# A change to a kernel

A Trainium2 kernel in raw Bass. Each change is traced through the code before it is run; then its result is given, and at the end why.

## The inputs

From the reference program:

~~~python
D_MODEL = 1024
BATCH = 1
SEQ = 512
DEPTH = 1
HEAD_DIM = 64
N_FOX_HEADS = 8
N_DIL_HEADS = 8
FOX_WIDTH = N_FOX_HEADS * HEAD_DIM
DIL_WIDTH = N_DIL_HEADS * HEAD_DIM
MIX_WIDTH = FOX_WIDTH + DIL_WIDTH
IN_WIDTH = 3 * FOX_WIDTH + N_FOX_HEADS + 3 * DIL_WIDTH
DILATION_PATTERNS = ((128, 1), (512, 4), (2048, 16))
Q_BLOCK = 128
RMS_EPS = 1e-6
NEG_INF = -1e30
PEER_HEADS = 8
PEER_NKEYS = 128
PEER_EXPERTS = PEER_NKEYS * PEER_NKEYS
PEER_TOPK = 16
PEER_QDIM = 256
PEER_HALF = PEER_QDIM // 2
PEER_CHUNK = 128
N_RET_HEADS = 8
RET_HEAD_DIM = D_MODEL // N_RET_HEADS
RET_WIDTH = N_RET_HEADS * RET_HEAD_DIM
RET_CHUNK = 128
ROPE_BASE = 10000.0
CONV_WIDTH = D_MODEL
CONV_GROUPS = 8
CONV_K = 3
FFN_HIDDEN = -(-8 * D_MODEL // (3 * 256)) * 256
EPS = 1e-6
N_MOD = 6
IN_SPLITS = [RET_WIDTH, RET_WIDTH, RET_WIDTH, RET_WIDTH,
             CONV_WIDTH, CONV_WIDTH, CONV_WIDTH,
             D_MODEL, D_MODEL]
IN_COLS = sum(IN_SPLITS)
_drawn_inputs = setup_inputs
def setup_inputs(seed=0):
    out = dict(first_inputs(seed))
    for name, value in second_inputs(seed + 1).items():
        if name != "x":
            out[name + "_2"] = value
    return out
def setup_inputs(seed=0):
    import zlib
    import numpy as np
    out = dict(_drawn_inputs(seed))
    spreads = {}
    factors = {'b_forget': 23.696,
     'ada_b_2': 3.128,
     'norm_mix_g_2': 8.0,
     'ret_w_out_2': 2.751,
     'norm_ffn_g_2': 64.0,
     'final_norm_g_2': 7.828}
    for name, (base, spread) in spreads.items():
        noise = np.random.default_rng([zlib.crc32(name.encode()), seed]).standard_normal(out[name].shape)
        drawn = base * np.exp(spread * noise) if base else spread * noise
        out[name] = __import__('jax').numpy.asarray(drawn.astype(out[name].dtype))
    for name, factor in factors.items():
        out[name] = (out[name] * factor).astype(out[name].dtype)
    return out
~~~

## The kernel

This version passes the check below. Parts that the changes do not touch are left out, as marked.

~~~python
from contextlib import ExitStack
import numpy as np
import concourse.bass as bass
from concourse import mybir
F32 = mybir.dt.float32
F32R = mybir.dt.float32r
BF16 = mybir.dt.bfloat16
F16 = mybir.dt.float16
I32 = mybir.dt.int32
U32 = mybir.dt.uint32
ALU = mybir.AluOpType
ACT = mybir.ActivationFunctionType
AX = mybir.AxisListType
T = 512
ND = 384
FAR = 1e30
LOWEST = -3.0e38
EPS = 1e-6
GATE_SCALE = 16384.0
NRAW = 6
LATE = 12
# ... lines 22 to 40 left out
    def wait_ge(self, sem, value):
        if self.past.get(sem.num, 0) < value:
            self.past[sem.num] = value
            self.e.wait_ge(sem, value)
# ... lines 45 to 50 left out
class Feed:
    def __init__(self):
        self.load, self.high, self.low, self.unit, self.done = 0, 0, 0, 0, 0
# ... lines 54 to 57 left out
    def room(self, i):
        return apart(i) or before(i) < self.done
# ... lines 60 to 119 left out
def timeline():
    feed, side, spare = Feed(), Beside(), Beside()
    def group(u, name="tile"):
        yield from feed.next_unit()
        for k in range(8):
            yield (name, u, k)
            if k == 7:
                feed.done = u + 1
            yield from side.tick()
            yield from spare.tick()
    def abreast(us, name="tile"):
# ... lines 131 to 135 left out
        feed.done = us[-1] + 1
    def rms_add(r, k, half=None):
# ... lines 138 to 146 left out
    def norm_rows(n, half, *rows):
        for k in rows:
# ... lines 149 to 152 left out
    def out_in_halves(us, name, r, n):
# ... lines 154 to 162 left out
        for i, u in enumerate(us):
            for k in range(8):
                yield ("tile_half", u, k, 1)
            feed.done = u + 1
# ... lines 167 to 173 left out
    def in_halves(us, r, n):
        feed.unit = us[-1] + 1
        for half in range(2):
# ... lines 177 to 184 left out
        feed.done = us[-1] + 1
# ... lines 186 to 196 left out
    yield ("table", 2)
# ... lines 198 to 217 left out
    feed.done = 2
# ... lines 219 to 261 left out
        at = {}
# ... lines 263 to 284 left out
    def modulate(first, last, lag, pace):
        for n in range(first, last + lag):
            if n < last:
                yield ("mod_load", n)
            if n - lag >= first:
                yield ("mod_part", n - lag)
# ... lines 291 to 307 left out
    feed.done = U_OUT + 3
# ... lines 309 to 315 left out
    def dots():
        for s in range(3):
            yield ("gather", s)
        for s in range(128 - LATE):
            if s + 3 < 128 - LATE:
                yield ("gather", s + 3)
            yield ("dot", s)
            yield 2.85
        yield ("dots_end", 0)
    dot = dots()
    def some(n):
        while n > 0:
            piece = next(dot, None)
# ... lines 329 to 333 left out
    def routed(tb):
# ... lines 335 to 341 left out
        yield ("gate", tb)
# ... lines 343 to 355 left out
    def route():
# ... lines 357 to 363 left out
        yield ("sparse_index",)
# ... lines 365 to 367 left out
    def follow(hp):
# ... lines 369 to 371 left out
        if hp > 1:
            yield ("token", hp - 2)
# ... lines 374 to 385 left out
    yield ("token", 0)
    yield ("key", 2)
    yield ("query", 4)
    yield ("token", 1)
    yield ("key", 3)
    yield ("token", 2)
# ... lines 392 to 397 left out
    def background():
        yield from routes
        yield from spare.rest()
        yield ("mod_end", 0)
# ... lines 402 to 404 left out
        yield ("gate_turn", 0)
        yield 3.0
        more, due, dots_due = iter(()), 0.0, 0.0
        for n in range(98):
            if n in (0, 32):
                more, due = route_more(n // 32 + 1), 0.0
            if n in (30, 62):
                for piece in more:
                    yield piece
                yield ("gate_turn", n // 32 + 1)
            if n % 2 and n > 2:
                yield ("grid", n - 3)
                yield ("grid", n - 2)
# ... lines 418 to 420 left out
            if 0 <= n - 1 < 96:
                yield ("weigh", n - 1)
# ... lines 423 to 435 left out
    for i in range(128):
# ... lines 437 to 440 left out
        if i == 0:
            yield ("key", 15)
            yield ("token", 14)
            yield ("token", 15)
# ... lines 445 to 447 left out
        yield ("hidden", i)
        if i in (1, 2):
            yield ("rows", i - 1)
        if i == 126:
            yield from activate(0)
            yield from activate(1)
            yield ("active_low", 0)
    def prepare():
        yield ("angle",)
        yield 8
        for s in range(2):
            for part in range(3):
                yield ("rotation", s, part)
                yield 8
        yield ("rotation_end",)
    def axpys():
        for s in range(LATE + 128):
            if s + 5 < LATE + 128:
                yield ("gather_v", s + 5)
            if s < LATE:
                yield ("dot_late", s)
            else:
                yield ("axpy", s - LATE)
            if s == LATE - 1:
                yield ("dots_end", 1)
# ... lines 473 to 477 left out
    yield ("active_low", 1)
    side.start(axpys())
    for i in range(124):
        yield from feed.next_unit()
        for d in range(8):
            yield ("tile", U_V + i, d)
            if d == 7:
                feed.done = U_V + i + 1
            if i > 3:
                yield from side.tick()
        yield from activate(i + 3)
        yield ("active_low", i + 2)
        if i == 123:
            yield ("active_low", 126)
            yield from activate(127)
            yield ("active_low", 127)
    yield from side.rest()
    for i in range(124, 128):
        yield from feed.next_unit()
    for d in range(8):
        for i in range(124, 128):
# ... lines 499 to 511 stand in the diff
    yield ("ones2", 0)
    yield ("ones2", 1)
    yield ("first_ones",)
    yield ("warm", 6, 0)
    for half in range(2):
# ... lines 517 to 520 left out
    def project(h):
        u = U_RET + 4 * h
        if h == 0:
            yield from in_halves([u, u + 1, u + 2], 4, 2)
            yield ("r_copy", h)
            yield ("rope", h, 0)
            yield from group(u + 3)
            yield ("rope", h, 1)
        else:
            yield from group(u)
            yield ("rope", h, 0)
            yield from group(u + 1)
            yield ("rope", h, 1)
# ... lines 534 to 536 left out
        yield ("r_turn", h)
# ... lines 538 to 576 left out
    for m in range(8):
# ... lines 578 to 580 left out
        if m == 2:
            yield ("mod_end", 1)
        if m < 2:
            yield ("first_norm", m)
# ... lines 585 to 622 left out
    for m in range(7):
        for k in range(NF):
# ... lines 625 to 627 left out
            if n % 8 == 7:
                feed.done = U_DOWN + n // 8 + 1
# ... lines 630 to 633 left out
    yield ("table", 1)
    for half in range(2):
# ... lines 636 to 656 left out
def build_program(nc, x, wts, ut, vt, skt, small, cst, dmat, augd, pos, adat, crow, un, out):
    ctx = ExitStack()
    with ctx:
        base = -(-nc.sbuf_base // 64) * 64
        F = 106
        def sem(name):
            return ctx.enter_context(nc.semaphore(name))
        def at(name, kb, shape, dt):
            return nc.alloc_sbuf_tensor_at(name, shape, dt, offset=base + int(kb * 1024))
# ... lines 666 to 671 left out
        ident = at("ident", 56, [128, 128], F32)
        iota = at("iota", 56.5, [128, 128], F32)
        ones = at("ones", 57, [128, 128], F32)
        sm = at("sm", 57.75, [128, 121], F32)
        eps = at("eps", 58.25, [128, 1], F32)
# ... lines 677 to 682 stand in the diff
        SI = at("SI", 59, [128, 128], U32)
        HS = at("HS", 59.5, [128, 128], F32)
        XH = at("XH", 60, [128, 8, T], F32R)
        XL = at("XL", 76, [128, 8, T], F32R)
        TB = [at(f"T{i}", 92 + 2 * i, [128, T], F32) for i in range(7)]
        P = [ctx.enter_context(nc.psum_tensor(f"P{i}", [128, T], F32)) for i in range(8)]
        G1, G2, GF, GM, GN, GE = (sm[:, 8 * i:8 * i + 8] for i in range(6))
        ADB, CW, BF = sm[:, 48:96], sm[:, 96:120], sm[0:8, 120:121]
        SH_M, GT_M, SH_F, GT_F = mod[:, 0:8], mod[:, 16:24], mod[:, 24:32], mod[:, 40:48]
        XIN = at("XIN", F, [128, 8, T], F32)
        XG = at("XG", F + 16, [128, 8, T], F32R)
        XGL = [at(f"XGL{i}", F + (32, 34, 44, 46, 80, 82, 84, 86)[i], [128, T], F32R) for i in range(8)]
# ... lines 695 to 704 left out
        MH = at("MH", F + 16, [128, 8, T], F32R)
        ML = at("ML", F + 32, [128, 8, T], F32R)
        QK = [[at(f"QK{g}{i}", F + 48 + 16 * g + 4 * i, [128, 2, T], F32R) for i in range(4)] for g in range(2)]
        VV = [[at(f"VV{g}{i}", F + 80 + 4 * g + 2 * i, [128, 4, 128], F32R) for i in range(2)] for g in range(2)]
        hT = at("hT", F, [128, 8, T], F32)
# ... lines 710 to 736 left out
        GTL = [at(f"GTL{i}", F + (82.25, 79)[i], [128, 128], F32) for i in range(2)]
# ... lines 738 to 744 left out
        OM = [at(f"OM{i}", 96 + 2 * i, [128, 2, 2, 128, 2], F16) for i in range(2)]
        GS = [at(f"GS{i}", F + 16 + 8 * i, [128, 128, 16], F32) for i in range(2)]
        dg = nc.dram_tensor("gdram", [24, 128, 128, 16], F32, kind="Internal").ap()
        dh = nc.dram_tensor("hdram", [32, 128, 4, ND], F32, kind="Internal").ap()
        GI = [at(f"GI{i}", F + (16, 49)[i], [128, 24, 128], F32) for i in range(2)]
# ... lines 750 to 756 stand in the diff
        SIN = at("SIN", F + 92, [128, T], F32)
        PI = at("PI", F + 84, [128, T], I32)
        VR = [[at(f"VR{i}{j}", F + 16 + 4 * i + 2 * j, [128, 4, 128], F32R) for j in range(2)] for i in range(2)]
        RU = [at(f"RU{i}", F + 24 + 2 * i, [128, T], F32) for i in range(2)]
        RW = at("RW", F + 28, [128, T], F32)
        RQ = at("RQ", F + 30, [128, T], F32)
        RH = at("RH", F + 32, [128, 8, T], F32R)
        RL = at("RL", F + 48, [128, 8, T], F32R)
        QR = [[at(f"QR{i}{j}", F + 64 + 8 * i + 2 * j, [128, T], F32R) for j in range(4)] for i in range(2)]
# ... lines 766 to 773 left out
        CH = at("CH", F + 64, [128, 8, T], F32R)
        CL = at("CL", F + 80, [128, 8, T], F32R)
# ... lines 776 to 804 left out
        s_const, s_sq, s_sum, s_ones = sem("s_const"), sem("s_sq"), sem("s_sum"), sem("s_ones")
# ... lines 806 to 820 left out
        s_pairs, s_gsub, s_gexp, s_gate = sem("s_pairs"), sem("s_gsub"), sem("s_gexp"), sem("s_gate")
        s_gt, s_it, s_gtv = sem("s_gt"), sem("s_it"), sem("s_gtv")
        s_oml = sem("s_oml")
        s_hot, s_om, s_grid, s_gs, s_gelu = sem("s_hot"), sem("s_om"), sem("s_grid"), sem("s_gs"), sem("s_gelu")
        s_act, s_ah, s_al = sem("s_act"), sem("s_ah"), sem("s_al")
# ... lines 826 to 831 stand in the diff
        s_ones2, s_root1, s_r1 = sem("s_onesr"), sem("s_root1"), sem("s_r1")
        s_rope, s_qrh, s_qrl, s_rcopy = sem("s_rope"), sem("s_qrh"), sem("s_qrl"), sem("s_rcopy")
        s_rt, s_rcen, s_vrh, s_vrl, s_silu = sem("s_rt"), sem("s_rcen"), sem("s_vrh"), sem("s_vrl"), sem("s_silu")
        s_rsc, s_rdm, s_srh, s_srl = sem("s_rsc"), sem("s_rdm"), sem("s_srh"), sem("s_srl")
        s_rval, s_rsq, s_rg, s_rones = sem("s_rval"), sem("s_rsq"), sem("s_rg"), sem("s_rones")
# ... lines 837 to 847 left out
        def score_bank(n):
            return P[(2, 3, 7)[n % 3] if n < 56 else (7, 3)[n % 2]]
        def qkv_home(g, j):
            return (2, 3, 6)[j] if g == 0 else (3 * g + j) % 2
        def square_slot(k):
# ... lines 853 to 860 stand in the diff
        nth_root = (1, 2, 4, 5, 3)
        root_of = (0, 1, 4, 2)
        nth_row = (0, 8, 16, 32)
        half_p = first_halves(("ones", "down_end", "tile_half"))
        half_v = first_halves(("sum", "root", "norm", "norm_low", "mixed", "remixed", "added", "stored"))
# ... lines 866 to 915 left out
        def _(e):
# ... lines 917 to 965 left out
            def again():
                s.wait_ge(s_ml, 16)
                for j in range(4):
                    s.wait_ge(d_x[j], 16)
                    e.dma_start(hT[:, 2 * j:2 * j + 2, :], xt[:, 2 * j:2 * j + 2, :]).then_inc(d_x[j], 16)
# ... lines 971 to 974 left out
            def hidden(i):
# ... lines 976 to 982 left out
            def grid(n):
# ... lines 984 to 1006 left out
            def mod_load(n):
# ... lines 1008 to 1023 left out
            def r_turn(h):
# ... lines 1025 to 1029 left out
            def stored(q, half):
# ... lines 1031 to 1035 left out
                e.dma_start(ot[:, w, cols(half)], hT[:, w, cols(half)]).then_inc(d_x[2 * q + half], 16)
# ... lines 1037 to 1039 left out
            work = {f.__name__: f for f in (
                begin, begin_more, begin_rest, load, slopes, positions, forget, again, subkeys, hidden, grid, fetch,
                angle, mod_load, r_turn, stored, store_end)}
# ... lines 1043 to 1046 left out
        def _(e):
            p = Port(e)
            def product(bank, u, c, H, L, start, stop):
                wh, wl = wh_of(u), wl_of(u)
                w = slice(c * 128, c * 128 + 128)
                e.matmul(bank, wh[:, w], H, start=start, stop=False)
                e.matmul(bank, wh[:, w], L, start=False, stop=False)
                return e.matmul(bank, wl[:, w], H, start=False, stop=stop)
# ... lines 1055 to 1164 left out
            def tile(u, k):
                if k == 0 or U_OUT <= u < U_OUT + 3:
                    p.wait_ge(low_sem(u), LOW_COUNT[u])
                H, L, last = XH[:, k, :], XL[:, k, :], 7
                first = k == 0
                if u < 4:
                    bank = qkv_bank(u)
                    H, L = XG[:, k, :], XGL[k][:, :]
# ... lines 1173 to 1176 left out
                elif u < U_WQ:
                    bank = out_bank(u)
                    H, L = MH[:, k, :], ML[:, k, :]
# ... lines 1180 to 1185 left out
                elif u < U_V:
                    bank = u_bank(u)
                    H, L = H[:, 0:ND], L[:, 0:ND]
# ... lines 1189 to 1202 left out
                elif u < U_MIX:
                    bank, kind = gate_bank(u)
                    if kind == 1:
                        H, L = RH[:, k, :], RL[:, k, :]
                        p.wait_ge(s_rl, k + 1)
                    elif kind == 3:
                        H, L = CH[:, k, :], CL[:, k, :]
# ... lines 1210 to 1217 left out
                t = product(out_, u, k, H, L, first, k == last)
                if k == last:
                    t.then_inc(s_used, 1)
            def tile_half(u, k, half):
# ... lines 1222 to 1224 left out
                H, L = XH[:, k, w], XL[:, k, w]
                if u < U_WQ:
                    bank = out_bank(u)
                    H, L = MH[:, k, w], ML[:, k, w]
# ... lines 1229 to 1245 left out
                t = product(P[bank][:, w], u, k, H, L, k == 0, k == 7)
# ... lines 1247 to 1250 left out
            def ones_(r, j, half):
                p.wait_ge(s_const, 1)
                w = cols(half)
                done = s_half_p if half == 0 else s_ones
                bank = P[ones_bank[r]]
                if j == 0:
# ... lines 1257 to 1265 left out
                    e.matmul(bank[:, w], ones[:, :], square_slot(0)[:, w], start=True, stop=False).then_inc(done, 1)
                else:
                    wait_square(p, r, 7, half)
                    e.matmul(bank[:, w], ones[:, :], square_slot(7)[:, w], start=False, stop=True).then_inc(done, 1)
            def v_turn(g, t):
                p.wait_ge(s_vcopy, g + 1)
                p.wait_ge(s_const, 2)
# ... lines 1273 to 1324 left out
            def token(hp):
# ... lines 1326 to 1333 left out
            def rows(half):
                p.wait_ge(s_sc, 16 + half)
                p.wait_ge(s_qpl, 16 + half)
                for i, part in ((6, XH), (7, XL)):
# ... lines 1338 to 1343 left out
            def gate_turn(tb):
# ... lines 1345 to 1353 left out
            def grid(n):
# ... lines 1355 to 1370 left out
            def warm(n, bank):
                p.wait_ge(s_const, 1)
                if bank == 0:
                    p.wait_ge(s_h, 9)
                for _ in range(n):
                    e.matmul(P[bank][:, 0:128], ones[:, :], ones[:, :], start=True, stop=True)
            def ones2(half):
                w = cols(half)
# ... lines 1379 to 1392 stand in the diff
                p.wait_ge(s_rcopy, h + 1)
                if h:
                    p.wait_ge(s_rcen, h)
                transposes(P[7], TB[0], 4).then_inc(s_rt, 1)
            def r_scores(h, kb):
# ... lines 1398 to 1428 left out
            def down(m, k, u, c, half):
# ... lines 1430 to 1441 left out
                H, L = ffn_part(k)
                t = product(P[bank][:, w], u, c, H[:, w], L[:, w], k == 0, k == NF - 1)
# ... lines 1444 to 1450 left out
            work = {f.__name__: f for f in (
                tile, tile_half, v_turn, scores, turn, values, key, token, rows, rows_turn, gate_turn, grid, warm, ones2, first_ones,
                r_turn, r_scores, r_values, r_root, down)}
# ... lines 1454 to 1458 left out
        def _(e):
# ... lines 1460 to 1464 left out
            def tt(dst, a, b, op):
                return e.tensor_tensor(dst, a, b, op)
            def stt(dst, a, scalar, b, op0, op1):
                return e.scalar_tensor_tensor(out=dst, in0=a, scalar=scalar, in1=b, op0=op0, op1=op1)
            def constants():
                e.memset(ones[:, :], 1.0)
                e.memset(eps[:, :], EPS)
                e.memset(eps2[:, :], EPS * EPS).then_inc(s_const, 1)
# ... lines 1473 to 1499 left out
                    v.wait_ge(s_half_a, half_a["root", r, 0])
                else:
                    v.wait_ge(s_root, nth_root[r])
                e.reciprocal(RR[r][:, w], RT[r][:, w]).then_inc(s_half_v if half == 0 else s_factor, 1)
            def norm(n, k, half):
# ... lines 1505 to 1517 stand in the diff
                stt(t, src[:, k, w], gain[:, k:k + 1], factor[:, w], ALU.mult,
                    ALU.mult).then_inc(s_half_v if half == 0 else s_t, 1)
            def norm_low(n, k, half):
                w = cols(half)
                if half == 0:
                    v.wait_ge(s_half_a, half_a["norm", n, k, 0])
# ... lines 1524 to 1530 stand in the diff
                    shift = (SH_M, SH_F)[n - 2]
                    stt(XL[:, k, w], t, shift[:, k:k + 1], H, ALU.add, ALU.subtract).then_inc(done, 1)
            def masks():
                v.wait_ge(d_masks, 16)
                e.tensor_copy(ident[:, :], CS[:, 0:128])
                e.tensor_copy(iota[:, :], CS[:, 128:256])
                e.tensor_copy(invf[:, :], CS[:, 1792:1793]).then_inc(s_const, 1)
# ... lines 1538 to 1567 left out
            def qk_split(g, j):
                q = QK[g % 2]
                bank = P[qkv_home(g, j)]
                for half in range(2):
                    src = bank[64 * half:64 * half + 64, :]
                    H, L = q[2 * j][0:64, half, :], q[2 * j + 1][0:64, half, :]
                    v.wait_ge(s_qkh, 4 * g + 2 * j + half + 1)
                    if j == 0:
                        stt(L, src, -0.125, H.bitcast(F32), ALU.mult, ALU.subtract).then_inc(s_qkl, 1)
                    else:
                        tt(L, src, H.bitcast(F32), ALU.subtract).then_inc(s_qkl, 1)
            def v_turn(g, t):
                src = P[4 + t % 2][:, :].rearrange("p (b c) -> p b c", b=4)
                H, L = VV[g % 2]
                v.wait_ge(s_vh, g + 1)
                tt(L[:, :, :], src, H[:, :, :].bitcast(F32), ALU.subtract).then_inc(s_tr[t % 2], 1)
            def soft(n, g, h, qb):
# ... lines 1585 to 1587 left out
                v.wait_ge(s_const, 3 if dilated(g) else 4)
                mask = MDB if dilated(g) else MCB
                bank = score_bank(n)[:, 0:kw]
                e.tensor_tensor_reduce(out=bank, in0=bank, in1=mask[:, (3 - qb) * 128:T], scale=1.0, scalar=3.0e38,
                                       op0=ALU.add, op1=ALU.min, accum_out=st[:, c:c + 1]).then_inc(s_min, 1)
            def normal(n, g, h, qb):
# ... lines 1594 to 1597 left out
                if dilated(g):
                    v.wait_ge(s_const, 4)
                    step(e.tensor_tensor_reduce(out=p_[:, 0:kw], in0=p_[:, 0:kw], in1=CNT[:, (3 - qb) * 128:T],
                                                scale=1.0, scalar=0.0, op0=ALU.mult, op1=ALU.add,
# ... lines 1602 to 1616 left out
            def values(g, h, t, tv):
                rows = slice(64 * h, 64 * h + 64)
                v.wait_ge(s_mh, 2 * g + h + 1)
                tt(ML[rows, place(g), :], P[6][rows, :], MH[rows, place(g), :].bitcast(F32),
                   ALU.subtract).then_inc(s_ml, 1)
            def mixed(m, half):
# ... lines 1623 to 1628 left out
                tt(hT[:, m, w], P[m % 4][:, w], hT[:, m, w], ALU.add).then_inc(s_half_v if half == 0 else s_h, 1)
# ... lines 1630 to 1671 left out
            def gate(tb):
# ... lines 1673 to 1723 left out
            def rows(half):
# ... lines 1725 to 1727 left out
            def sparse_index():
# ... lines 1729 to 1732 left out
            def dot(n):
# ... lines 1734 to 1736 left out
                e.tensor_tensor_reduce(out=b[:, :], in0=b[:, :], in1=XT[:, :], scale=1.0, scalar=0.0, op0=ALU.mult,
                                       op1=ALU.add, accum_out=HS[:, n:n + 1]).then_inc(s_rows, 1)
            def dot_late(r):
                b, n = GV[r % 6], 128 - LATE + r
                v.wait_ge(d_row[r % 6], 16 * row_count_v(r))
                e.tensor_tensor_reduce(out=b[:, :], in0=b[:, :], in1=XT[:, :], scale=1.0, scalar=0.0, op0=ALU.mult,
                                       op1=ALU.add, accum_out=HS[:, n:n + 1]).then_inc(s_rows, 1)
            def dots_end(part):
# ... lines 1745 to 1747 left out
            def axpy(n):
# ... lines 1749 to 1755 left out
            def gate_turn(tb):
# ... lines 1757 to 1780 left out
            def weigh(n):
# ... lines 1782 to 1796 left out
                tt(t.rearrange("p (g t) -> p g t", g=24), HI[g % 2][:, j, :].rearrange("p (g t) -> p g t", g=24),
                   GI[n % 2][:, :, o:o + 16], ALU.mult).then_inc(s_act, 1)
            def active_low(i):
                t = TB[2 + i % 3][:, 0:ND]
                v.wait_ge(s_ah, i + 1)
# ... lines 1802 to 1812 stand in the diff
                own()
                if part == 0:
                    step(e.tensor_scalar(qn[:, :], ang[:, :], float(1.0 / (2 * np.pi)), shift, ALU.mult,
                                         ALU.add).then_inc(s_v, 1))
                    own()
# ... lines 1818 to 1820 left out
                elif part == 1:
                    step(stt(dst[:, :], qn[:, :], -6.28125, ang[:, :], ALU.mult, ALU.add).then_inc(s_v, 1))
                    own()
                    step(stt(dst[:, :], qn[:, :], -float(np.float32(0.0019350051879882812)), dst[:, :], ALU.mult,
                             ALU.add).then_inc(s_v, 1))
                else:
                    step(stt(dst[:, :], qn[:, :], -float(rest), dst[:, :], ALU.mult, ALU.add).then_inc(s_v, 1))
                    own()
                    if shift:
                        step(e.tensor_scalar(dst[:, :], dst[:, :], float(np.pi / 2), None, ALU.add).then_inc(s_v, 1))
                        own()
                    e.tensor_scalar(dst[:, :], dst[:, :], float(np.float32(3.1415925)), float(np.float32(-3.1415925)),
                                    ALU.min, ALU.max).then_inc(s_arg, 1)
            def rotation_end():
# ... lines 1835 to 1837 left out
            def mod_part(n):
                if n >= NM:
# ... lines 1840 to 1844 left out
                    e.tensor_tensor_reduce(out=a[:, :], in0=a[:, :], in1=cb[:, 512 * half:512 * half + 512], scale=1.0,
                                           scalar=0.0, op0=ALU.mult, op1=ALU.add,
                                           accum_out=MP[:, at_:at_ + 1]).then_inc(s_msum, 1)
            def mod_end(i):
# ... lines 1849 to 1858 left out
                if i == 0:
                    own()
                    step(tt(gmod[:, g], gmod[:, g], GF, ALU.mult).then_inc(s_v, 1))
                last["gmod", i] = step.n
            def second(d):
                v.wait_ge(s_y, d + 1)
                tt(hT[:, d, :], P[d][:, :], hT[:, d, :], ALU.add).then_inc(s_h, 1)
            def sum2(i, k):
                acc = square_slot2(i, 0)
                v.wait_ge(s_sq2[i], k + 1)
                if k > 1:
                    v.wait_ge(s_sum2[i], k - 1)
                tt(acc[:, :], acc[:, :], square_slot2(i, k)[:, :], ALU.add).then_inc(s_sum2[i], 1)
            def first_norm(half):
# ... lines 1873 to 1875 left out
            def rope(h, j):
# ... lines 1877 to 1889 left out
                H, L = QR[h % 2][2 * j], QR[h % 2][2 * j + 1]
                tt(L[:, :], u[:, :], H[:, :].bitcast(F32), ALU.subtract).then_inc(s_qrl, 1)
            def r_turn(h):
# ... lines 1893 to 1903 left out
                H, L = VR[h % 2]
                v.wait_ge(s_vrh, h + 1)
                tt(L[:, :, :], u4, H[:, :, :].bitcast(F32), ALU.subtract).then_inc(s_vrl, 1)
# ... lines 1907 to 1920 left out
            def r_first(k):
                v.wait_ge(s_r1, 2)
                step(stt(hT[:, k, :], hT[:, k, :], GF[:, k:k + 1], R1[:, :], ALU.mult, ALU.mult).then_inc(s_v, 1))
# ... lines 1924 to 1977 left out
            def merged(m):
                v.wait_ge(s_xh, 24 + m + 1)
                v.wait_ge(s_mg, m + 1)
                tt(XL[:, m, :], MG[:, m, :], XH[:, m, :].bitcast(F32), ALU.subtract).then_inc(s_xl, 1)
            def remixed(m, half):
# ... lines 1983 to 1989 left out
                stt(hT[:, m, w], P[m % 4][:, w], GT_M[:, m:m + 1], hT[:, m, w], ALU.mult,
                    ALU.add).then_inc(s_half_v if half == 0 else s_h, 1)
            def ffn_up(m):
                g = TB[m % 5]
                H, L = ffn_part(m)
# ... lines 1995 to 1998 left out
                tt(L, g[:, :], H.bitcast(F32), ALU.subtract).then_inc(s_fl, 1)
            def added(m, half):
# ... lines 2001 to 2009 left out
                stt(hT[:, m, w], P[bank][:, w], GT_F[:, m:m + 1], hT[:, m, w], ALU.mult,
                    ALU.add).then_inc(s_half_v if half == 0 else s_h, 1)
            def stored(q, half):
                w = cols(half)
                wait_factor(v, 3, half)
                v.wait_ge(s_gain, 8 + half if q else 4)
                rows = hT[:, 4 * q:4 * q + 4, w]
                tt(rows, rows, RR[3][:, w].unsqueeze(1).to_broadcast([128, 4, T // 2]),
                   ALU.mult).then_inc(s_half_v if half == 0 else s_h, 1)
# ... lines 2019 to 2025 stand in the diff
            for name, *a in timeline():
                if name in work:
                    work[name](*a)
        @block.scalar
        def _(e):
            c = Port(e)
            def copy(dst, src):
                return e.activation(dst, src, ACT.Copy)
            def high(i):
                c.wait_ge(d_w[i % NRAW], 16 * (i // NRAW + 1))
                wait_room(c, i)
                copy(wh_of(i)[:, :], RAW[i % NRAW][:, :]).then_inc(s_high, 1)
            def gained(k):
                c.wait_ge(d_x[k // 2], 16)
                c.wait_ge(d_small, 16)
                e.activation(XG[:, k, :], XIN[:, k, :], ACT.Copy, scale=G1[:, k:k + 1]).then_inc(s_xg, 1)
            def near():
                c.wait_ge(d_masks, 16)
                c.wait_ge(s_t, 8)
                copy(MDB[:, :], CS[:, 768:1280]).then_inc(s_const, 1)
            def counts():
                copy(CNT[:, :], CS[:, 256:768])
                copy(MCB[:, :], CS[:, 1280:1792]).then_inc(s_const, 1)
            def square(r, k, half):
# ... lines 2050 to 2058 left out
                src = XIN if r == 0 else hT
                e.activation(square_slot(k)[:, w], src[:, k, w], ACT.Square).then_inc(s_half_a if half == 0 else s_sq, 1)
            def root(r, half):
# ... lines 2062 to 2065 left out
                else:
# ... lines 2067 to 2070 left out
                    src, least = P[ones_bank[r]], eps
                c.wait_ge(s_const, 1)
                e.activation(RT[r][:, w], src[:, w], ACT.Sqrt, bias=least[:, 0:1],
                             scale=1.0 / 1024).then_inc(s_half_a if half == 0 else s_root, 1)
            def gain(k, half):
# ... lines 2076 to 2080 left out
                e.activation(hT[:, k, w], hT[:, k, w], ACT.Copy, scale=GE[:, k:k + 1]).then_inc(s_gain, 1)
            def table(n):
                c.wait_ge(s_const, 1)
                e.activation(early[:, n:n + 1], eps[:, 0:1], ACT.Sqrt)
            def norm(n, k, half):
                w = cols(half)
                if half == 0:
                    c.wait_ge(s_half_v, half_v["norm", n, k, 0])
                else:
                    c.wait_ge(s_t, 8 * n + k + 1)
                done = s_half_a if half == 0 else s_xh
                if n == 0:
# ... lines 2093 to 2102 stand in the diff
                    e.activation(CA[1][:, :], CA[1][:, :], ACT.Exp).then_inc(s_fox_a, 1)
                    c.wait_ge(s_fox_a, 1)
                    e.activation(CA[2][:, :], CA[1][:, :], ACT.Ln, bias=1.0).then_inc(s_fox_a, 1)
                elif part == 1:
                    c.wait_ge(s_fox_v, 6)
                    copy(CR[0][:, :], CA[0][:, :]).then_inc(s_fox_a, 1)
            def qk_split(g, j):
# ... lines 2110 to 2116 left out
                else:
                    c.wait_ge(s_const, 2)
                for half in range(2):
                    H, src = QK[g % 2][2 * j][0:64, half, :], bank[64 * half:64 * half + 64, :]
                    if j == 0:
                        e.activation(H, src, ACT.Copy, scale=-0.125).then_inc(s_qkh, 1)
                    else:
                        copy(H, src).then_inc(s_qkh, 1)
            def v_copy(g):
# ... lines 2126 to 2131 left out
                copy(TB[6 - g % 2][:, :], P[qkv_home(g, 2)][:, :]).then_inc(s_vcopy, 1)
            def v_turn(g, t):
# ... lines 2134 to 2136 left out
                copy(VV[g % 2][0][:, :, :], P[4 + t % 2][:, :].rearrange("p (b c) -> p b c", b=4)).then_inc(s_vh, 1)
            def soft(n, g, h, qb):
# ... lines 2139 to 2143 left out
                dst, src = TB[n % 5][:, 0:kw], score_bank(n)[:, 0:kw]
                if dilated(g):
                    e.activation(dst, src, ACT.Exp, bias=st[:, j:j + 1], scale=-1.0).then_inc(s_exp, 1)
                else:
                    e.activation(dst, src, ACT.Exp, bias=st[:, j:j + 1], scale=-1.0,
                                 accum_out=st[:, j + 2:j + 3]).then_inc(s_exp, 1)
            def turn(n, g, h, qb, t):
# ... lines 2151 to 2157 left out
                copy(turned(PTH, n // 4, qb), src).then_inc(s_pth, 1)
            def values(g, h, t, tv):
                rows = slice(64 * h, 64 * h + 64)
                c.wait_ge(s_val, 2 * g + h + 1)
                copy(MH[rows, place(g), :], P[6][rows, :]).then_inc(s_mh, 1)
            def subkeys(i):
                c.wait_ge(d_sk, 16)
                w = slice(1024 * i, 1024 * i + 1024)
                copy(SKH[:, w], SKR[:, w]).then_inc(s_skh, 1)
            def query(hp):
# ... lines 2168 to 2170 left out
                copy(QPH[hp % 2][:, :], P[hp % 4][:, :]).then_inc(s_qph, 1)
            def key(hp):
# ... lines 2173 to 2175 left out
                copy(TB[hp % 2][:, :], P[4 + hp % 2][:, :]).then_inc(s_keyc, 1)
            def token(hp):
                c.wait_ge(s_tok, hp + 1)
                src = P[6 + hp % 2]
                copy(S[3][:, hp, :], src[:, 384:512])
                for tb in range(3):
                    t = copy(S[tb][:, hp, :], src[:, 128 * tb:128 * tb + 128])
                t.then_inc(s_sc, 1)
            def rows(half):
                c.wait_ge(s_tok, 17 + half)
                copy(XT[:, 512 * half:512 * half + 512], P[6][:, :]).then_inc(s_sc, 1)
            def dots_end(part):
# ... lines 2188 to 2190 left out
            def gate(tb):
# ... lines 2192 to 2194 left out
            def gate_turn(tb):
                c.wait_ge(s_gt, tb + 1)
                copy(IT[:, 32 * tb:32 * tb + 32, :, :].rearrange("p n a t -> p a n t"),
                     P[4][:, 0:256].rearrange("p (a n t) -> p a n t", a=2, t=4)).then_inc(s_it, 1)
            def weigh(n):
# ... lines 2200 to 2203 left out
                for j in range(4):
                    r, o = divmod(j, 2)
                    at_ = 4 * (n % 32) + j
                    t = e.activation(OM[n % 2][:, 1, r, :, o], OE[n % 3][:, 0, r, :, o], ACT.Copy,
                                     scale=GTL[n // 32 % 2][:, at_:at_ + 1])
                t.then_inc(s_oml, 1)
            def grid(n):
# ... lines 2211 to 2215 left out
                e.activation(GS[g % 2][:, :, o:o + 4].rearrange("p i t -> p t i"),
                             P[6 + n % 2][:, :].rearrange("p (t i) -> p t i", t=4), ACT.Copy,
                             scale=1.0 / GATE_SCALE).then_inc(s_gs, 1)
            def hidden(i):
# ... lines 2220 to 2226 left out
            def activate_(i):
# ... lines 2228 to 2233 left out
                copy(AH[i % 4][:, :], TB[2 + i % 3][:, 0:ND]).then_inc(s_ah, 1)
            def mod_load(n):
# ... lines 2236 to 2239 left out
            def mod_part(n):
# ... lines 2241 to 2246 left out
            def rotation(i, part):
                if part == 2:
                    dst = (SIN, COS)[i]
                    c.wait_ge(s_arg, i + 1)
                    e.activation(dst[:, :], dst[:, :], ACT.Sin).then_inc(s_sin, 1)
            def square2(i, k):
                c.wait_ge(s_h, 8 + k + 1)
                if k > 2:
                    c.wait_ge(s_sum2[i], k - 2)
                dst = square_slot2(i, k)[:, :]
# ... lines 2257 to 2263 stand in the diff
            def rope(h, j):
                c.wait_ge(s_rope, 2 * h + j + 1)
                if h >= 2:
                    c.wait_ge(s_rsc, 4 * (h - 1))
                copy(QR[h % 2][2 * j][:, :], RU[j][:, :]).then_inc(s_qrh, 1)
            def r_copy(h):
# ... lines 2270 to 2272 left out
                copy(TB[0][:, :], P[ret_home(h, 2)][:, :]).then_inc(s_rcopy, 1)
            def r_turn(h):
# ... lines 2275 to 2277 left out
                copy(VR[h % 2][0][:, :, :], TB[1][:, :].rearrange("p (b c) -> p b c", b=4)).then_inc(s_vrh, 1)
# ... lines 2279 to 2282 left out
            def r_decay(h, kb):
# ... lines 2284 to 2287 left out
                copy(SRH[:, offs[kb]:offs[kb + 1]], TB[5 + n % 2][:, 0:T - 128 * kb]).then_inc(s_srh, 1)
            def r_values(h):
# ... lines 2290 to 2292 left out
                e.activation(RSQ[:, :], P[4][:, :], ACT.Square).then_inc(s_rsq, 1)
            def r_root(h):
# ... lines 2295 to 2297 left out
                e.activation(RQ[:, :], P[5][:, :], ACT.Sqrt, bias=eps[:, 0:1], scale=1.0 / 128).then_inc(s_rroot, 1)
            def r_end(h):
                c.wait_ge(s_ry, h + 1)
                copy(RH[:, h, :], TB[2 + h % 2][:, :]).then_inc(s_rh, 1)
            def conv_c(m):
# ... lines 2303 to 2305 left out
                copy(TB[m % 2][:, :], P[conv_banks(m)[1]][:, :]).then_inc(s_cc, 1)
            def conv_begin():
                c.wait_ge(s_rones, 8)
            def conv(m):
                c.wait_ge(s_cv, m + 1)
                copy(CH[:, m, :], TB[m % 2][:, :]).then_inc(s_ch, 1)
# ... lines 2312 to 2321 left out
            def merged(m):
                c.wait_ge(s_mg, m + 1)
                c.wait_ge(s_used, U_GATE + 30)
                copy(XH[:, m, :], MG[:, m, :]).then_inc(s_xh, 1)
            def ffn_gate(m):
                c.wait_ge(s_used, U_FFN + 2 * m + 1)
                if m >= 5:
                    c.wait_ge(s_fl, m - 4)
                e.activation(TB[m % 5][:, :], P[2 * (m % 2)][:, :], ACT.Silu).then_inc(s_fs, 1)
            def ffn_up(m):
                c.wait_ge(s_fu, m + 1)
# ... lines 2333 to 2339 stand in the diff
            for name, *a in timeline():
                if name in work:
                    work[name](*a)
        @block.gpsimd
        def _(e):
# ... lines 2345 to 2372 left out
            def mod_part(n):
# ... lines 2374 to 2392 left out
            def gather_v(n):
                g.wait_ge(s_used, U_V)
                g.wait_ge(s_rows, rows_done(n - 6) if n > 5 else 130 - LATE)
                table, s = (un, 128 - LATE + n) if n < LATE else (vt.rearrange("a b d -> (a b) d"), n - LATE)
                e.indirect_dma_start(GV[n % 6][:, :], None, table, bass.IndirectOffsetOnAxis(
                    ap=SI[:, s:s + 1], axis=0)).then_inc(d_row[n % 6], 16)
            work = {f.__name__: f for f in (low, fill, mod_part, gather, gather_v)}
# ... lines 2400 to 2485 left out
~~~

## The check

Each version is built for the chip and then run in the instruction-level simulator with its race detector on. The run must end, and the outputs must be finite and agree with the reference within bounds. A version can fail by a data race, a semaphore race, a deadlock, NaN or inf, wrong values, a read of memory that it has not written, or a refusal by the build. The simulator fills memory that was never written with NaN and refuses most reads of bytes that still belong to an earlier tile.

## Change 1, to the kernel above

~~~diff
--- before.py
+++ after.py
@@ -499,13 +499,13 @@
             yield ("tile", U_V + i, d)
         yield ("rows_turn", d)
         yield ("second", d)
-        for s in range(2):
+        for s in (1, 0):
             yield ("square2", s, d)
         if d > 1:
-            for s in range(2):
+            for s in (1, 0):
                 yield ("sum2", s, d - 1)
         if d == 0:
-            yield ("table", 0)
+            yield ("both_gains",)
             yield from feed.low_to(U_RET + 3)
     feed.done = U_RET
     yield ("warm", 9, 0)
@@ -677,6 +677,7 @@
         eps2 = at("eps2", 58.3125, [128, 1], F32)
         early = at("early", 58.34375, [128, 4], F32)
         mod = at("mod", 58.375, [128, 48], F32)
+        gboth = at("gboth", 57.5, [128, 8], F32)
         gmod = at("gmod", 58.5625, [128, 16], F32)
         st = at("st", 58.625, [128, 64], F32)
         invf = at("invf", 58.875, [128, 1], F32)
@@ -750,7 +751,6 @@
         HI = [at(f"HI{i}", F + 28 + 6 * i, [128, 4, ND], F32) for i in range(2)]
         AH = [at(f"AH{i}", F + (40, 41.5, 43, 86)[i], [128, ND], F32R) for i in range(4)]
         AL = [at(f"AL{i}", F + (44.5, 46, 47.5, 87.5)[i], [128, ND], F32R) for i in range(4)]
-        ones_eps = at("ones_eps", F + 69, [128, 128], F32)
         SUM = at("SUM", F + 70, [128, 1024], F32)
         GV = [at(f"GV{i}", 60 + 4 * i, [128, 1024], F32) for i in range(6)]
         COS = at("COS", F + 90, [128, T], F32)
@@ -826,6 +826,7 @@
         s_arg, s_sin = sem("s_arg"), sem("s_sin")
         s_csil, s_mprod, s_msum = sem("s_csil"), sem("s_mprod"), sem("s_msum")
         s_rows = sem("s_rows")
+        s_both = sem("s_both")
         s_y = sem("s_y")
         s_sq2 = [sem(f"s_sqr{i}") for i in range(2)]
         s_sum2 = [sem(f"s_sumr{i}") for i in range(2)]
@@ -853,8 +854,8 @@
             return TB[0] if k == 0 else TB[4] if k == 7 else TB[1 + (k - 1) % 3]
         def square_slot2(s, k):
             return ((TB[0], TB[4])[s] if k == 0 else ((TB[2], TB[1]), (TB[5], TB[3]))[s][k % 2])
-        def norm_slot(k):
-            return TB[1 + k % 3]
+        def norm_slot(k, n=0):
+            return TB[(2, 3, 1)[k % 3] if n == 2 else 1 + k % 3]
         def ret_home(h, j):
             return (0, 1, 7, 5)[j] if h == 0 else (0, 1, 6)[(4 * (h - 1) + j) % 3]
         ones_bank = (0, 4, 4, 4)
@@ -1379,14 +1380,12 @@
                 p.wait_ge(s_h, 10 + half)
                 p.wait_ge(s_sum2[1], 6)
                 e.matmul(P[1 + half][:, w], ones[:, :], TB[4][:, w], start=True, stop=False)
-                p.wait_ge(s_sum2[0], 6)
-                e.matmul(P[1 + half][:, w], ones_eps[:, :], TB[0][:, w], start=False, stop=False)
-                p.wait_ge(s_sq2[0], 8)
-                e.matmul(P[1 + half][:, w], ones_eps[:, :], square_slot2(0, 7)[:, w], start=False, stop=False)
                 p.wait_ge(s_sq2[1], 8)
                 e.matmul(P[1 + half][:, w], ones[:, :], square_slot2(1, 7)[:, w], start=False, stop=True).then_inc(s_ones2, 1)
             def first_ones():
                 p.wait_ge(s_h, 15)
+                p.wait_ge(s_sum2[0], 6)
+                p.wait_ge(s_sq2[0], 8)
                 e.matmul(P[6][:, :], ones[:, :], TB[0][:, :], start=True, stop=False)
                 e.matmul(P[6][:, :], ones[:, :], square_slot2(0, 7)[:, :], start=False, stop=True).then_inc(s_ones2, 1)
             def r_turn(h):
@@ -1505,13 +1504,13 @@
                 w = cols(half)
                 src = XIN if n == 0 else hT
                 gain = (G1, G2, gmod[:, 0:8], gmod[:, 8:16])[n]
-                t = norm_slot(k)[:, w]
+                t = norm_slot(k, n)[:, w]
                 v.wait_ge(d_small, 16)
                 factor = RR[root_of[n]]
                 wait_factor(v, root_of[n], half)
                 if n >= 2:
                     v.wait_ge(s_v, last["gmod", n - 2])
-                if n == 2:
+                if n == 2 and k == 2:
                     v.wait_ge(s_ones2, 3)
                 if k >= 3:
                     wait_xl(v, n, k - 3, half)
@@ -1524,7 +1523,7 @@
                 else:
                     v.wait_ge(s_xh, 8 * (0, 1, 2, 4)[n] + k + 1)
                 done = s_half_v if half == 0 else s_xl
-                t, H = norm_slot(k)[:, w], XH[:, k, w].bitcast(F32)
+                t, H = norm_slot(k, n)[:, w], XH[:, k, w].bitcast(F32)
                 if n < 2:
                     tt(XL[:, k, w], t, H, ALU.subtract).then_inc(done, 1)
                 else:
@@ -1802,11 +1801,12 @@
                 tt(AL[i % 4][:, :], t, AH[i % 4][:, :].bitcast(F32), ALU.subtract).then_inc(s_al, 1)
             ang, qn = TB[5], TB[6]
             def angle():
-                e.memset(ones_eps[:, :], EPS)
                 v.wait_ge(d_sk, 32)
                 step(e.tensor_copy(ang[:, :], PI[:, :]).then_inc(s_v, 1))
                 own()
                 step(e.tensor_scalar(ang[:, :], ang[:, :], invf[:, 0:1], None, ALU.mult).then_inc(s_v, 1))
+            def both_gains():
+                tt(gboth[:, :], GF, GF, ALU.mult).then_inc(s_both, 1)
             def rotation(i, part):
                 dst, shift = ((SIN, 0.0), (COS, 0.25))[i]
                 rest = 2 * np.pi - 6.28125 - 0.0019350051879882812
@@ -2019,7 +2019,7 @@
             work = {f.__name__: f for f in (
                 constants, slopes, gained, low, root, norm, norm_low, masks, forget, scaled, qk_split, v_copy, v_turn, soft, normal, turn_low,
                 values, mixed, subkeys, query, top, places, candidates, pair, gate, chosen, index, gate_turn, iotas, hot, weigh, angle,
-                rotation, rotation_end, mod_part, mod_end, rows, sparse_index, active_low, dot, dot_late, dots_end, axpy, second, sum2, first_norm, rope, r_turn,
+                rotation, rotation_end, both_gains, mod_part, mod_end, rows, sparse_index, active_low, dot, dot_late, dots_end, axpy, second, sum2, first_norm, rope, r_turn,
                 r_decay, r_low, r_first, r_values, r_factor, r_end, conv_begin, conv, merge_a, merge_b, merged, remixed,
                 ffn_up, added, stored)}
             work |= {"sum": sum_, "activate": activate_}
@@ -2093,10 +2093,10 @@
                     c.wait_ge(d_ad[0], 16)
                     c.wait_ge(d_ad[1], 16)
                 if n < 2:
-                    copy(XH[:, k, w], norm_slot(k)[:, w]).then_inc(done, 1)
+                    copy(XH[:, k, w], norm_slot(k, n)[:, w]).then_inc(done, 1)
                 else:
                     shift = (SH_M, SH_F)[n - 2]
-                    e.activation(XH[:, k, w], norm_slot(k)[:, w], ACT.Identity, bias=shift[:, k:k + 1]).then_inc(done, 1)
+                    e.activation(XH[:, k, w], norm_slot(k, n)[:, w], ACT.Identity, bias=shift[:, k:k + 1]).then_inc(done, 1)
             def forget(part):
                 if part == 0:
                     c.wait_ge(s_fox_v, 3)
@@ -2257,7 +2257,12 @@
                 if i == 0:
                     e.activation(dst, hT[:, k, :], ACT.Square).then_inc(s_sq2[0], 1)
                 else:
-                    e.activation(dst, hT[:, k, :], ACT.Square, scale=GF[:, k:k + 1]).then_inc(s_sq2[1], 1)
+                    c.wait_ge(s_both, 2)
+                    e.activation(dst, hT[:, k, :], ACT.Square, scale=gboth[:, k:k + 1]).then_inc(s_sq2[1], 1)
+            def both_gains():
+                c.wait_ge(s_both, 1)
+                c.wait_ge(s_const, 1)
+                e.activation(gboth[:, :], gboth[:, :], ACT.Sqrt, bias=eps[:, 0:1]).then_inc(s_both, 1)
             def first_root():
                 c.wait_ge(s_ones2, 3)
                 e.activation(R1[:, :], P[6][:, :], ACT.Sqrt, bias=eps[:, 0:1], scale=1.0 / 1024).then_inc(s_root1, 1)
@@ -2333,7 +2338,7 @@
                 copy(ffn_part(m)[0], TB[m % 5][:, :]).then_inc(s_fh, 1)
             work = {f.__name__: f for f in (
                 high, gained, near, counts, square, root, gain, table, norm, forget, qk_split, v_copy, v_turn, soft, turn, values, subkeys, query, key,
-                token, gate, gate_turn, weigh, grid, hidden, rows, dots_end, mod_load, mod_part, rotation, square2,
+                token, gate, gate_turn, weigh, grid, hidden, rows, dots_end, mod_load, mod_part, rotation, square2, both_gains,
                 first_root, rope, r_copy, r_turn, r_decay, r_values, r_root, r_end, conv_c, conv_begin, conv, gate_a,
                 gate_b, merged, ffn_gate, ffn_up)}
             work["activate"] = activate_
~~~

### Trace

1. The hunks in diff order.
 - Timeline, `d` loop: the pair order becomes `(1, 0)` for `square2` and `sum2`. `("table", 0)` at `d == 0` becomes `("both_gains",)`.
 - Allocation: `gboth` is added at 57.5 KiB, [128, 8] F32. `ones_eps` at F+69 is dropped.
 - Semaphore: `s_both` is added.
 - `norm_slot(k, n=0)`: for n == 2 the slots are `TB[2], TB[3], TB[1]`.
 - Tensor engine: `ones2` loses two `ones_eps` matmuls and the waits `s_sum2[0] >= 6` and `s_sq2[0] >= 8`. `first_ones` gains those two waits.
 - Vector: `norm` and `norm_low` pass `n`, and `s_ones2 >= 3` is waited only at `k == 2`. The `ones_eps` memset goes. `both_gains` writes `gboth = GF * GF` and increments `s_both`.
 - Scalar: `norm` passes `n`. `square2` with i == 1 waits `s_both >= 2` and scales by `gboth`. `both_gains` takes a square root in place and increments `s_both`.
 - `both_gains` is registered in the vector and scalar work lists.

2. Space for `gboth`. `ones` starts at 57 KiB and takes 128 * 4 = 512 bytes, so it ends at 57.5. `gboth` takes 32 bytes, up to 57.53125. `sm` starts at 57.75. None of the printed allocations lies between. Lines 666 to 671 are left out, so the verdict does not rest on that gap.

3. Is the arithmetic equivalent? Before, the second sum was the sum of (GF*h)^2 plus EPS times the sum of h^2, the latter through `ones_eps`. Now `gboth = sqrt(GF*GF + EPS)`, and `Square` with `scale=gboth` gives h^2 * (GF^2 + EPS). The Trainium skill, in "ScalarE: Activation LUTs", states that an ACTIVATE computes `func(scale * in + bias)`, and that scale may be a per-partition pointer operand, so `gboth[:, k:k+1]` is a legal scale. The columnwise sum over partitions and `k` agrees with the old one. The formula closes.

4. Operand legality of the two new instructions. The vector multiply reads `GF`, which is `sm[:, 16:24]`, twice from SBUF at the same start partition and writes [128, 8] F32. The quadrants agree. Scalar `Sqrt` reads and writes the same 32 bytes per partition with bias `eps[:, 0:1]`, the operand form that `first_root` also uses. `eps` is written by the memset ahead of `s_const`'s first increment, which the scalar version waits for. `GF` has been loaded by then: vector `norm` waits `d_small >= 16` on its earlier calls.

5. The moved waits on the tensor engine. `first_ones` reads `TB[0]` and `square_slot2(0, 7)`, which is `(TB[2], TB[1])[1] = TB[1]`. Its new waits cover both: `sum2(0, k)` runs for k = 1 to 6 (from `d > 1`, d = 2 to 7), giving six increments, and `square2(0, k)` gives eight. `ones2` reads `TB[4]` and `square_slot2(1, 7) = TB[3]`, covered by `s_sum2[1] >= 6` and `s_sq2[1] >= 8`. The waits match their readers.

6. The narrowed wait in vector `norm`. For n == 2, k = 0 writes `TB[2]` and k = 1 writes `TB[3]`, while `first_ones` reads `TB[0]` and `TB[1]`. Only k = 2 writes `TB[1]`, and it waits for `s_ones2 >= 3`. `TB[3]` is read by `ones2` for the same columns, and the norm factor depends on that result through `wait_factor`. `TB[2]` held `square_slot2(0, 6)`, read by vector `sum2(0, 6)`, which completes before `s_sum2[0]` reaches 6. The body of `wait_factor` is left out, but nothing printed contradicts the order.

7. Who increments `s_both`, and where? There are two increments in all: vector `both_gains` with `.then_inc(s_both, 1)`, and scalar `both_gains`, also `.then_inc(s_both, 1)`. The semaphore and the names are new, so no unchanged left-out line can raise it or yield `both_gains`. A value of 2 therefore needs the scalar `both_gains` to have completed.

8. Is that instruction ahead of the first wait for 2 on the scalar queue? The scalar block emits its work with `for name, *a in timeline()`, in yield order. For `d == 0` the printed order is:
 - `("rows_turn", 0)`, which is not a scalar work item;
 - `("second", 0)`, also not a scalar work item;
 - `("square2", 1, 0)`, from `for s in (1, 0)`;
 - `("square2", 0, 0)`;
 - no `sum2`, since 0 > 1 is false;
 - `("both_gains",)`, from `if d == 0`.
 So `square2(1, 0)` is emitted before `both_gains`.

9. The body of `square2(1, 0)`: it waits `s_h >= 9`. With k = 0 it skips the `s_sum2` wait. As i == 1 it takes the `else` branch with `c.wait_ge(s_both, 2)`. `Port.wait_ge` emits the wait when `self.past.get(sem.num, 0) < value`; here 0 < 2, so it is emitted at this point. It is placed before the activation and before every later scalar instruction.

10. Can anything let it through? `second(0)` on vector depends on `s_y`, not on these squares, and raises `s_h` to 9. Vector then reaches its own `both_gains`, which waits for nothing new and raises `s_both` to 1. The other increment sits behind the blocked wait in the scalar stream. The Trainium skill, in "The Big Picture", says that each engine has its own instruction stream with its own program counter, so the scalar queue does not step over its wait. `s_both` stays at 1.

11. What follows elsewhere. At d = 1, `square2` is again scalar work and never issues. At d = 2 vector reaches `sum2(1, 1)` and waits `s_sq2[1] >= 2`, while the semaphore remains 0. The tensor engine can finish its `second` inputs, but `ones2` waits `s_sum2[1] >= 6`. All three stop, and the output stores are never reached.

12. Would the old order have mattered? `table(0)` carried no semaphore, so its place after the squares was harmless. Its replacement is a producer that the squares of the same iteration need, in the same slot of the timeline. The middle trip (d = 4) and the last trip (d = 7) would be satisfied by a `both_gains` at d = 0, but the first trip is not.

13. Could another fault come first? `gboth` is written by vector alone before the stop, and its scalar read is never issued. The norm slot changes lie after the stop. Nothing in steps 2 to 6 shows a race or a refusal. The circular wait at `square2(1, 0)` is met on every schedule, since it comes from program order on one engine. The forecast is a deadlock: scalar waits for `s_both >= 2` ahead of its own second increment.

Verdict before the run: it deadlocks (chance of passing: 2 in 100).

### Result

The version deadlocked.

~~~text
DeadlockException: Deadlock detected!
simulate(): machine quiescent with 32 timeline(s) still parked — deadlock:
  core 0 I-12065: parked on SemWait { wait: SyncWait { sync_type: semaphore, id: 216, ant_name: Some("s_sumr1"), wait_mode: sem_ge_imm, wait_value: Some(6), wait_reg: None }, receive_overhead_ns: 29 }
  core 0 I-1369: parked on SemWait { wait: SyncWait { sync_type: semaphore, id: 142, ant_name: Some("s_low_v"), wait_mode: sem_ge_imm, wait_value: Some(269), wait_reg: None }, receive_overhead_ns: 0 }
  core 0 I-21553: parked on SemWait { wait: SyncWait { sync_type: semaphore, id: 214, ant_name: Some("s_sqr1"), wait_mode: sem_ge_imm, wait_value: Some(2), wait_reg: None }, receive_overhead_ns: 7 }
  core 0 I-25864: parked on SemWait { wait: SyncWait { sync_type: semaphore, id: 211, ant_name: Some("s_both"), wait_mode: sem_ge_imm, wait_value: Some(2), wait_reg: None }, receive_overhead_ns: 8 }
[cut]
~~~

## Trying a fix

Steps 8 to 11 found it: scalar's `square2(1, 0)` is I-25864, parked on `s_both` for 2. The `s_sumr1` 6 wait is `ones2`, `s_sqr1` 2 is vector `sum2(1, 1)`. The owner of `s_low_v` 269 is unprinted; the message is cut. The producer must come first.

~~~diff
--- before.py
+++ after.py
@@ -500,4 +500,6 @@
         yield ("rows_turn", d)
         yield ("second", d)
+        if d == 0:
+            yield ("both_gains",)
         for s in (1, 0):
             yield ("square2", s, d)
@@ -506,5 +508,4 @@
                 yield ("sum2", s, d - 1)
         if d == 0:
-            yield ("both_gains",)
             yield from feed.low_to(U_RET + 3)
     feed.done = U_RET
~~~

Vector raises `s_both` to 1 after `second(0)`, scalar takes its root and raises it to 2, and only then meets `square2(1, 0)`. No count changes, and `feed.low_to` keeps its place. The risks are faults the deadlock hid: a left-out tensor sharing the 32 bytes at 57.5 KiB, or the rotated norm slots and the narrowed `s_ones2` wait. The printed lines order those slots, so a pass is likely. Chance of passing: 83 in 100.

The patched version passed the check.

The pass confirms that moving the yield lets the `s_both` wait at 2 end, and that no hidden fault fails the check. It was not run on a chip. The patch cures the fault and keeps the whole change. The forecast's "The printed lines order those slots" goes too far: the bodies of `wait_factor` and `wait_xl` are left out.

## Why change 1 failed

A wait whose missing increment stands later in the same engine's stream can never end. The order comes from `for name, *a in timeline()`, which emits in yield order, and from the Trainium skill's "The Big Picture": each engine has its own instruction stream. Before the change `square2` scaled by `GF` and waited for no such increment, and `table(0)` in the late slot raised nothing. The cycle lies in the program, so a chip would hang as well (not run).

The trace in hindsight. The forecast was right; steps 8 to 10 decided it, and the values of steps 9 and 11 appear in the message. Step 12 is loose in "`table(0)` carried no semaphore": its body calls `c.wait_ge(s_const, 1)`, though `Port.wait_ge` emits no wait there, since `table(2)` had already waited for that value on scalar. It makes no increment, which is what the argument needs. Step 6 is false in "Only k = 2 writes `TB[1]`": k = 5 writes it too, but later in vector's stream, behind the same wait. Step 2 left the gap at 57.5 KiB partly to left-out lines, and step 6 left `wait_factor` unseen. The patched version keeps the `gboth` placement, the slot rotation and the narrowed `s_ones2` wait, so the check accepts all three together.

To carry over. When a new instruction produces a value through a semaphore that a consumer on the same engine waits for, expand the first loop trip in emission order and confirm that the producer comes before that wait.
